# A change to a kernel

A Trainium2 kernel in raw Bass. Each change is traced through the code before it is run; then its result is given, and at the end why.

## The inputs

From the reference program:

~~~python
D_MODEL = 1024
BATCH = 1
SEQ = 256
DEPTH = 2
N_META = 16
ATT_BLOCK = 128
ATT_HEADS = 16
ATT_HEAD_DIM = 64
DN_HEADS = 8
DN_HEAD_DIM = 128
DN_CONV = 4
DN_CHUNK = 64
FFN_DIM = 2816
FFN_CONV = 3
N_ATTN_LAYERS = (DEPTH + 1) // 2
N_DN_LAYERS = DEPTH // 2
ATT_HD = ATT_HEADS * ATT_HEAD_DIM
DN_HD = DN_HEADS * DN_HEAD_DIM
ATT_IN = 4 * ATT_HD + ATT_HEADS
DN_IN = 4 * DN_HD + 2 * DN_HEADS
EPS = 1e-6
NEG = -1e30
N_A = DEPTH // 2
N_B = DEPTH - N_A
H_A = 16
NOPE_A = 64
ROPE_A = 32
V_A = 64
Q_LORA = 768
KV_LORA = 256
WIDTH_A = H_A * V_A
QBLOCK = 128
H_B = 16
HD_B = 64
WIDTH_B = H_B * HD_B
MOBA_BLOCK = 256
MOBA_TOPK = 3
QCHUNK = 8
THETA = 10000.0
LN_EPS = 1e-5
RMS_EPS = 1e-6
ALPHA = (2 * DEPTH) ** 0.25
BETA = (8 * DEPTH) ** (-0.25)
_drawn_inputs = setup_inputs
def setup_inputs(seed=0):
    out = dict(first_inputs(seed))
    for name, value in second_inputs(seed + 1).items():
        if name != "x":
            out[name + "_2"] = value
    return out
def setup_inputs(seed=0):
    import zlib
    import numpy as np
    out = dict(_drawn_inputs(seed))
    spreads = {}
    factors = {'mla_q_norm_2': 8.0, 'mla_kv_norm_2': 8.0}
    for name, (base, spread) in spreads.items():
        noise = np.random.default_rng([zlib.crc32(name.encode()), seed]).standard_normal(out[name].shape)
        drawn = base * np.exp(spread * noise) if base else spread * noise
        out[name] = __import__('jax').numpy.asarray(drawn.astype(out[name].dtype))
    for name, factor in factors.items():
        out[name] = (out[name] * factor).astype(out[name].dtype)
    return out
~~~

## The kernel

This version passes the check below. Parts that the changes do not touch are left out, as marked.

~~~python
# ... lines 1 to 4 stand in the diff
F32 = mybir.dt.float32
F32R = mybir.dt.float32r
ALU = mybir.AluOpType
ACT = mybir.ActivationFunctionType
AX = mybir.AxisListType.X
P = 128
D = 1024
KT = D // P
META = 16
SEQ = 256
T = META + SEQ
# ... lines 16 to 19 left out
DNH = 8
C = 96
NC = 3
TP = C * NC
PAD = TP - T
SLOTS = 3
LEVELS = 5
BASE = 8
HALF = 16
CHUNK = 8 * P
# ... lines 30 to 38 left out
def tables():
# ... lines 40 to 83 left out
    row = np.arange(P)[:, None]
# ... lines 85 to 99 left out
    at, where = 0, {}
# ... lines 101 to 109 left out
    at, where = 0, {}
# ... lines 111 to 113 left out
    return where, at
CHUNKS = {"attn": [8 * P] * 4, "out": [8 * P] * 4, "up": [8 * P] * 4, "down": [6 * P, 6 * P, 5 * P, 5 * P],
# ... lines 116 to 122 stand in the diff
KIND = {name: kind for name, kind, _ in STREAM}
UNITS = {name: n for name, _, n in STREAM}
PER = {name: len(CHUNKS[kind]) for name, kind, _ in STREAM}
EVERY = [(name, u, q) for name, _, n in STREAM for u in range(n) for q in range(PER[name])]
FIRST = {name: EVERY.index((name, 0, 0)) for name in KIND}
ROWS = ["post3", "lat", "ln_g1", "ln_b1", "ln_g2", "ln_b2"]
HALF_D = D // 2
class Steps:
# ... lines 131 to 136 left out
    def settle(self, upto=None):
        self.eng.wait_ge(self.sem, self.base + (self.n if upto is None else upto))
    def loop(self, start, stop, per, body):
        before = self.base + self.n
# ... lines 141 to 145 left out
def wait(eng, sem, value):
    if not isinstance(value, int) or value > 0:
        eng.wait_ge(sem, value)
def build(nc, x, table, params, rows, w, out):
# ... lines 150 to 152 left out
    with ctx:
        def sb(name, shape, rows=P):
            return ctx.enter_context(nc.sbuf_tensor(name, [rows, *shape], F32))
        def sem(name):
            return ctx.enter_context(nc.semaphore(name))
        banks = ctx.enter_context(nc.psum_tensor("banks", [P, 8, 512], F32))
        bank = [banks[:, i, :] for i in range(8)]
        ARENA = 73600
        X_AT, O_AT = ARENA, ARENA + 2 * 4 * KT * T
        SLAB = O_AT + 2 * 4 * KT * T
# ... lines 163 to 175 left out
        raw = sb("raw", [4, CHUNK])
# ... lines 177 to 179 left out
        m = sb("m", [KT, T])
        put_x, put_o = Place(X_AT, O_AT), Place(O_AT, SLAB)
        x_hi, x_lo = put_x("x_hi", [KT, T], dtype=F32R), put_x("x_lo", [KT, T], dtype=F32R)
        o_hi, o_lo = put_o("o_hi", [KT, T], dtype=F32R), put_o("o_lo", [KT, T], dtype=F32R)
        x_op, o_op = (x_hi, x_lo), (o_hi, o_lo)
# ... lines 185 to 192 stand in the diff
            rows, at, n = tcol[name]
            return tab[0:rows, at:at + n]
# ... lines 195 to 197 left out
        ident, ones, head_ones = tb("ident"), tb("ones"), tb("head_ones")
# ... lines 199 to 204 left out
        loaded = [sem(f"chunk{i}_loaded") for i in range(4)]
        hi_done, lo_done, chunk_used = sem("hi_done"), sem("lo_done"), sem("chunk_used")
# ... lines 207 to 226 left out
        gate, o_tmp = put("gate", [T]), put("o_tmp", [T])
# ... lines 228 to 237 left out
        put.at = rest
# ... lines 239 to 242 left out
        put.at = lat_at
# ... lines 244 to 270 left out
        put.at = 0
# ... lines 272 to 274 left out
        sel_r = put("sel_r", [HALF, P], dtype=F32R)
# ... lines 276 to 281 left out
        vb_all = put("vb_all", [DNH, NC, P], C)
        put.at -= 4 * DNH * TP
        v_all = put("v_all", [DNH, TP])
# ... lines 285 to 291 left out
        put_o.at = O_AT
# ... lines 293 to 295 left out
        sd_a, sd_b, sd_c = (put_o(n, [T], 64) for n in ("sd_a", "sd_b", "sd_c"))
# ... lines 297 to 305 stand in the diff
        NB = DNH * NC * BASE
        row_from = sq[0:C].rearrange("p s t -> p (s t)")[:, 0:(BASE - 1) * C]
        low, inv_b, part_b = q_raw[0:C, 0:NB], k_raw[0:C, 0:NB], th[0:C, 0:NB]
        neg_a = sb("neg_a", [1], 64)
        o_raw = kn_all
        dn = {n: sem("dn_" + n) for n in (
# ... lines 312 to 318 stand in the diff
        def slot(name, u, q):
            return chunk(name, u, q) % 4 if isinstance(u, int) else q
        def loads(name, u, q):
            return (chunk(name, u, q) // 4 + 1) * 16 if isinstance(u, int) else u * 16 + (FIRST[name] // 4 + 1) * 16
# ... lines 323 to 326 left out
        def split_hi(act, name, u, q):
            n, wd, at = chunk(name, u, q), chunk_width(name, q), slot(name, u, q)
            act.wait_ge(loaded[at], loads(name, u, q))
            if refilled(name, u, q):
                act.wait_ge(chunk_used, n - 3)
            nc.scalar.activation(w_hi[:, at, 0:wd], raw[:, at, 0:wd], ACT.Copy).then_inc(hi_done, 1)
        def split_lo(dve, name, u, q):
            n, wd, at = chunk(name, u, q), chunk_width(name, q), slot(name, u, q)
# ... lines 335 to 337 left out
        def split_after(eng, split, name, u, q):
            if not isinstance(u, int):
                split(eng, name, u + 1, q)
                return
            n = chunk(name, u, q) + 4
            if n < len(EVERY):
                split(eng, *EVERY[n])
        def weights_here(pe, name, u, q):
            pe.wait_ge(lo_done, chunk(name, u, q) + 1)
        def product(dst, q, w0, src, k, cols, first, last, m_cols=P):
            c0, c1 = cols
            hi, lo = w_hi[:, q, w0:w0 + m_cols], w_lo[:, q, w0:w0 + m_cols]
            nc.tensor.matmul(dst, hi, src[0][:, k, c0:c1], start=first, stop=False)
            nc.tensor.matmul(dst, hi, src[1][:, k, c0:c1], start=False, stop=False)
            return nc.tensor.matmul(dst, lo, src[0][:, k, c0:c1], start=False, stop=last)
        @block.sync
        def _(sp):
            half = KT // 2
            sp.dma_start(h[:, 0:half], x[:, 0:half]).then_inc(tokens_in[0], 16)
            sp.dma_start(tab[:, 0:early], table[:, 0:early]).then_inc(s_in, 16)
            sp.dma_start(par[:], params).then_inc(s_in, 16)
            sp.dma_start(h[:, half:], x[:, half:]).then_inc(tokens_in[1], 16)
            for name, kind, n in STREAM:
                def load(u):
                    w0 = 0
                    for q in range(PER[name]):
                        wd, at = chunk_width(name, q), slot(name, u, q)
                        if refilled(name, u, q):
                            sp.wait_ge(lo_done, chunk(name, u, q) - 3)
                        sp.dma_start(raw[:, at, 0:wd], w[name][u][:, w0:w0 + wd]).then_inc(loaded[at], 16)
                        w0 += wd
                def load_rows(dst, first):
                    at = ROWS.index(first) * D
                    sp.dma_start(dst[:, 0:2 * D], rows[:, at:at + 2 * D]).then_inc(rows_in[first], 16)
# ... lines 372 to 384 stand in the diff
                            sp.wait_ge(u_done, 8)
                            load_rows(m_flat, "ln_g1")
                elif name == "w_up1":
# ... lines 388 to 423 left out
        def sum_tile(pe, name, j, tiles, cols, static_j=None, where=7):
# ... lines 425 to 450 left out
        def rms_root(act, name, count, cols, dst, where=7, e="rms_row"):
# ... lines 452 to 459 left out
        def pre_norm_act(act, name, cols, h_base, between=None):
# ... lines 461 to 471 left out
        def keep_clock(count, at=0):
            for _ in range(count):
                nc.tensor.matmul(bank[at][:, 0:2 * P], ones_r, fixed_r[:, 0:2 * P], start=True, stop=True)
        def sums_pe(pe, name, tiles, cols, where=3):
# ... lines 476 to 648 left out
        def pe_project(pe, f, p):
# ... lines 650 to 693 left out
            def gates(part=range(KT)):
# ... lines 695 to 770 left out
        def attention_pe(pe):
            def step(p):
                first = isinstance(p, int) and p == 0
                queries, keys, sides, values, gates, turn_values = pe_project(pe, 0, p)
# ... lines 775 to 792 left out
        def late_attention_pe(pe, f):
            for p in range(PAIRS):
                queries, keys, sides, _, gates, _ = pe_project(pe, f, p)
# ... lines 796 to 963 left out
        def attention_dve(dve, st, f):
# ... lines 965 to 995 left out
            def norm(p, which):
                g = p + 8 * f
                raw, t_, dst, side, ready, bk = {
# ... lines 999 to 1077 left out
            def gates(p):
# ... lines 1079 to 1176 left out
        def ffn_pe(pe, f, after_first=None):
            cols = c0, c1 = ffn_span(f)
            name = f"w_up{f}"
            def unit(u, sides=(0, 1)):
# ... lines 1181 to 1201 left out
        def ffn_act(act, st, f, after_first=None):
# ... lines 1203 to 1220 left out
            def unit(u):
# ... lines 1222 to 1230 left out
        def ffn_dve(dve, st, f):
# ... lines 1232 to 1252 left out
            def unit(u):
# ... lines 1254 to 1258 left out
        def ffn_pool(pool, f):
            o0 = 0 if f == 0 else META
            def unit(u):
# ... lines 1262 to 1267 left out
            unit(0)
            with pool.Fori(1, FT // 2) as u:
                unit(u)
        def turn_at(n):
            h, left = divmod(n - DNH - 3, 3)
# ... lines 1273 to 1288 stand in the diff
                n_t = width(FULL)
                for g in range(GROUPS):
                    mm = nc.tensor.matmul(bank[7][ROW * g:ROW * (g + 1), 0:n_t], tb("two_of")[:, ROW - pos:2 * ROW - pos],
                                          (q_sq, k_sq)[which][:, g * n_t:(g + 1) * n_t],
                                          start=d == 0 and which == 0, stop=d == DNH - 1 and which == 1)
# ... lines 1294 to 1322 stand in the diff
                    pe.wait_ge(dn["rows"], 3)
                wait(pe, dn["qn"], h)
                wait(pe, dn["kn"], h)
                nc.tensor.matmul(bank[1][:, 0:T], sel_r[:, DNH + h, :], inv_r[:, 0, :], start=True, stop=True).then_inc(dn["bk"], 1)
                nc.tensor.matmul(bank[0][:, 0:T], sel_r[:, h, :], inv_r[:, 0, :], start=True, stop=True).then_inc(dn["bq"], 1)
            def spread_decay(h):
                if h == 0:
                    pe.wait_ge(dn["rows"], 3)
                    pe.wait_ge(dn["fixed"], 2)
                wait(pe, dn["dec"], h)
                gc_of = sum_gc_r[:, 0:C]
                nc.tensor.matmul(bank[5][0:C, 0:TP], gc_of, rows_d[:, h, :], start=True, stop=False)
                for c in range(NC):
                    cc = slice(c * C, (c + 1) * C)
                    nc.tensor.matmul(bank[5][0:C, cc], rows_d[:, h, cc], gc_neg_r[:], start=False, stop=False)
                nc.tensor.matmul(bank[5][0:C, 0:TP], ident_r[:], later_r[:], start=False, stop=True).then_inc(dn["diff"], 1)
# ... lines 1339 to 1349 stand in the diff
                pe.wait_ge(dn["qn"], h + 1)
                if h == 0:
# ... lines 1352 to 1358 stand in the diff
                    cc = slice(c * C, (c + 1) * C)
                    mm = nc.tensor.matmul(kq_psum[:, c, 0:2 * C], kn_all[:, h, cc], kq_all[:, h, :, cc], start=True, stop=True)
                mm.then_inc(dn["kk"], 1)
                wait(pe, dn["kt_out"], NC * h)
                for c in range(NC):
                    mm = nc.tensor.transpose(bank[2][0:C, c * P:(c + 1) * P], kn_all[:, h, c * C:(c + 1) * C], ident)
                mm.then_inc(dn["kt"], 1)
# ... lines 1366 to 1372 stand in the diff
                                          start=True, stop=True)
                mm.then_inc(dn["block"], 1)
# ... lines 1375 to 1380 stand in the diff
                    spread_norm(h + 1)
                    spread_decay(h + 1)
                prepare(h)
                if h:
# ... lines 1385 to 1403 stand in the diff
                if n < 2 * DNH:
# ... lines 1405 to 1407 left out
                wait(pe, dn["x_out"], n - DNH - 1)
# ... lines 1409 to 1434 left out
                mm.then_inc(dn["dd"], 1)
# ... lines 1436 to 1441 stand in the diff
                    mm = nc.tensor.transpose(bank[4 + n % 2][0:C, cc], src[:, n % DNH, cc], ident[0:C, 0:C])
# ... lines 1443 to 1448 stand in the diff
                if n >= LEVELS * DNH and n - 2 < LEVELS * DNH:
                    pe.wait_ge(dn["d_in"], (LEVELS - 1) * DNH)
                    keep_clock(4, 4)
                if DNH <= n - 2 < LEVELS * DNH:
                    update(n - 2)
                if TURN_FIRST + n - DNH < DNH:
                    turn(TURN_FIRST + n - DNH)
                if DNH <= n - 3 < (LEVELS - 1) * DNH:
# ... lines 1457 to 1466 stand in the diff
                if hd == 0:
# ... lines 1468 to 1473 left out
                mm.then_inc(dn["osum"], 1)
            for c in range(NC):
                cc = slice(c * C, (c + 1) * C)
                def first_half(hd):
                    g = c * DNH + hd
                    if c:
                        pe.wait_ge(dn["s_new"], g - DNH + 1)
                        wait(pe, dn["r"], g - 1 - DNH)
# ... lines 1482 to 1551 left out
        def dn_act(act, st):
# ... lines 1553 to 1557 left out
            def tap(d, which, dst):
                act.wait_ge(chunk_used, chunk("w_dn", d, which) + 1)
                nc.scalar.activation(dst[:, d, PAD:TP], dn_bank(d, which)[:, 0:T], ACT.Copy,
                                     scale=dn_conv_w(d, which, 3)).then_inc(dn["tap"], 1)
            def silu_sq(d, which, y, s):
                act.wait_ge(dn["conv"], 3 * d + which + 1)
                st(nc.scalar.activation(y[:, d, PAD:TP], y[:, d, PAD:TP], ACT.Silu))
                st.settle()
                wait(act, dn["ssq"], 2 * (d - 1) + which + 1)
                nc.scalar.activation(s[:, 0:T], y[:, d, PAD:TP], ACT.Square).then_inc(dn["sq"], 1)
            def project(d):
# ... lines 1569 to 1575 left out
                split_after(act, split_hi, "w_dn", d, 1)
                if last:
                    silu_sq(d, 1, kn_all, k_sq)
                    st(nc.scalar.activation(prime_out[:], eps["rms"], ACT.Sqrt))
# ... lines 1580 to 1597 stand in the diff
                nc.scalar.activation(root[:, 0:n_t], bank[7][:, 0:n_t], ACT.Sqrt, bias=eps["rms"]).then_inc(dn["root"], 1)
            def gate_columns():
                act.wait_ge(dn["bgt"], 1)
                nc.scalar.activation(bg_t[:], bank[3][0:C, 0:NC * 64], ACT.Copy).then_inc(dn["bgt_out"], 1)
# ... lines 1602 to 1614 stand in the diff
                st.settle()
                st(nc.scalar.activation(sd_b[bb], sd_a[bb], ACT.Exp, scale=-1.0))
                nc.scalar.activation(neg_a[bb], pr("a_log")[bb], ACT.Exp).then_inc(dn["negexp"], 1)
            def logarithm():
                st.settle()
                nc.scalar.activation(sd_a[bb], sd_b[bb], ACT.Ln, bias=ones[bb, 0:1]).then_inc(ln_done, 1)
            def fixed_operands():
                for c in range(NC):
                    st(nc.scalar.activation(later_r[:, c * C:(c + 1) * C], tb("later"), ACT.Copy))
                st.settle()
# ... lines 1625 to 1633 stand in the diff
                wait(act, dn["kt_out"], NC * (h - 1))
                nc.scalar.activation(dec[:, h % 2, :], bank[5][0:C, 0:TP], ACT.Exp).then_inc(dn["dec"], 1)
                act.wait_ge(dn["row"], h + 1)
                wait(act, dn["qd"], h - 1)
                st.settle()
                nc.scalar.activation(e_row[:, h % 2, :], bank[4][:, 0:TP], ACT.Exp).then_inc(dn["erow"], 1)
# ... lines 1640 to 1642 left out
            def key_copies(h):
                act.wait_ge(dn["kt"], h + 1)
                act.wait_ge(dn["dec"], h + 1)
                for c in range(NC):
                    nc.scalar.activation(kd_all[:, h, c, :], bank[2][0:C, c * P:(c + 1) * P], ACT.Copy,
# ... lines 1648 to 1653 stand in the diff
                    logarithm()
                if d == 3:
                    fixed_operands()
            for h in range(DNH):
# ... lines 1658 to 1667 stand in the diff
                    src, dst = lower(src, n // DNH), lower(dst, n // DNH)
# ... lines 1669 to 1676 stand in the diff
                        g = c * DNH + hd
# ... lines 1678 to 1683 left out
                    if 1 <= hd <= DNH:
                        g = c * DNH + hd - 1
                        act.wait_ge(dn["o"], g + 1)
                        nc.scalar.activation(o_raw[:, hd - 1, c * C:(c + 1) * C], bank[4 + (hd - 1) % 2][:, 0:C],
                                             ACT.Copy).then_inc(dn["o_out"], 1)
                    if c == NC - 1 and hd >= 2:
                        act.wait_ge(dn["o_out"], 2 * DNH + hd - 1)
                        wait(act, dn["osum"], hd - 3)
                        nc.scalar.activation(sq[:, hd % 2, TAIL[0]:T], o_raw[:, hd - 2, PAD + TAIL[0]:TP],
                                             ACT.Square).then_inc(dn["osq"], 1)
            act.wait_ge(dn["osum"], DNH)
            nc.scalar.activation(root[:, 0:width(TAIL)], bank[6][:, 0:width(TAIL)], ACT.Sqrt, bias=eps["rms"],
                                 scale=1.0 / P).then_inc(dn["oroot"], 1)
# ... lines 1697 to 1700 left out
        def dn_dve(dve, st):
            bb = slice(32, 40)
            small_splits(dve, split_lo, "w_beta_a")
            dve.wait_ge(chunk_used, chunk("w_beta_a", 0, 3) + 1)
            dve.wait_ge(dn["zero"], 1)
            nc.vector.tensor_scalar(sd_c[bb], bank[3][bb, 0:T], pr("dt_bias")[bb], None, ALU.add).then_inc(dn["raw"], 1)
            def conv(d, which, y):
                dve.wait_ge(dn["tap"], 3 * d + which + 1)
                for back in (1, 2, 3):
# ... lines 1710 to 1714 left out
                    else:
                        ins.then_inc(dn["conv"], 1)
            def project(d):
                last = d == DNH - 1
                conv(d, 0, qd_all)
                split_after(dve, split_lo, "w_dn", d, 0)
                conv(d, 1, kn_all)
                split_after(dve, split_lo, "w_dn", d, 1)
                if last:
                    inverses()
# ... lines 1725 to 1731 stand in the diff
                dve.wait_ge(ln_done, 2)
                st(nc.vector.scalar_tensor_tensor(sd_c[bb], sd_c[bb], 0.0, sd_a[bb], ALU.max, ALU.add))
                st.settle()
                st(nc.vector.tensor_scalar(g_pad[bb, PAD:TP], sd_c[bb], neg_a[bb], None, ALU.mult))
                st.settle()
# ... lines 1737 to 1740 left out
            def two_parts():
# ... lines 1742 to 1744 left out
                st.settle()
                st(nc.vector.tensor_copy(bg_two[0:64], rows_d[0:64, 0, :].bitcast(F32)))
                st(nc.vector.tensor_tensor(bg_two[64:128], bg[0:64], rows_d[0:64, 0, :].bitcast(F32), ALU.subtract))
            def own_rows():
# ... lines 1749 to 1758 stand in the diff
                dve.wait_ge(dn["root"], 1)
                st(nc.vector.reciprocal(rstd[:, 0:n_t], root[:, 0:n_t]))
                st.settle()
                st(nc.vector.tensor_copy(high, rstd[:, 0:n_t]))
                st.settle()
                st(nc.vector.scalar_tensor_tensor(both, high.bitcast(F32), tb("minus_low"), rstd[:, 0:n_t], ALU.mult, ALU.add))
                st.settle()
                nc.vector.tensor_tensor(grouped(inv_r[:, 0, :]), both.bitcast(F32).unsqueeze(1).to_broadcast([P, GROUPS, n_t]),
                                        tb("own_group").unsqueeze(2).to_broadcast([P, GROUPS, n_t]), ALU.mult).then_inc(dn["inv"], 1)
            def gate_factors():
                dve.wait_ge(dn["eg"], 1)
# ... lines 1770 to 1776 left out
            def prep(h):
                dve.wait_ge(dn["kk"], h + 1)
                dve.wait_ge(dn["dec"], h + 1)
                dve.wait_ge(dn["bgt_out"], 1)
# ... lines 1781 to 1787 left out
                nc.vector.tensor_tensor(qd_all[:, h, :], qd_all[:, h, :], e_row[:, h % 2, :], ALU.mult).then_inc(dn["qd"], 1)
                nc.vector.tensor_tensor(by_chunk(qk_all[:, h, :]), kq_psum[:, :, C:2 * C], by_chunk(dec[:, h % 2, :]), ALU.mult).then_inc(dn["qk"], 1)
            for d in range(DNH):
                project(d)
                if d == 3:
                    gates()
                if d == 4:
# ... lines 1795 to 1802 stand in the diff
                    normalise(h + 1)
                prep(h)
# ... lines 1805 to 1815 stand in the diff
                st(nc.vector.tensor_tensor(inv3[:, :, 0:k], inv3[:, :, 0:k], part3[:, :, 0:k], ALU.subtract))
                st.settle()
            def expand(n):
                full = d_in[:, n, :].rearrange("p (c b t) -> p c b t", c=NC, t=BASE)
                own = inv3[:, n * NC:(n + 1) * NC, :].unsqueeze(2).to_broadcast([C, NC, C // BASE, BASE])
# ... lines 1821 to 1824 left out
            for n in range(DNH, LEVELS * DNH + 2):
                if n < LEVELS * DNH:
                    lv = n // DNH
                    dve.wait_ge(dn["clear"], lv)
                    wait(dve, dn["dd"], n - DNH - 1)
# ... lines 1830 to 1839 left out
                if n > DNH + 1:
# ... lines 1841 to 1845 left out
                        nc.vector.tensor_tensor(old, old, sub_all(bank[2 + k % 2][lo, 0:TP], hi), ALU.subtract).then_inc(dn["d"], 1)
# ... lines 1847 to 1852 stand in the diff
                    dve.wait_ge(dn["ks"], g + 1)
                    dve.wait_ge(dn["u"], c * DNH + hd - 1)
                    dve.wait_ge(dn["vt_out"], DNH)
                    nc.vector.scalar_tensor_tensor(r_st[:, hd % 2, :], bank[hd % 2][0:C, 0:P], nbz[:, c, hd:hd + 1],
                                                   vb_all[:, hd, c, :], ALU.mult, ALU.add).then_inc(dn["r"], 1)
                def state(hd):
# ... lines 1859 to 1862 left out
                    else:
                        nc.vector.scalar_tensor_tensor(s_t[:, hd, :], s_t[:, hd, :], g_last[:, hd, c:c + 1],
# ... lines 1865 to 1871 stand in the diff
                    if hd < DNH and c:
# ... lines 1873 to 1879 left out
            dve.wait_ge(dn["oroot"], 1)
            n_t = width(TAIL)
            nc.vector.reciprocal(rstd[:, 0:n_t], root[:, 0:n_t]).then_inc(dn["oinv"], 1)
            dve.wait_ge(dn["ot"], DNH)
            for hd in range(DNH + 1):
                if hd < DNH:
                    dve.wait_ge(dn["ospread"], DNH if hd else 1)
                    b0, at = O_SPREAD[hd]
                    o_cols = grouped(o_gate[:, hd, TAIL[0]:T])
                    nc.vector.scalar_tensor_tensor(o_cols, o_cols, pr("o_gain"), banks[:, b0:b0 + 4, at:at + n_t],
                                                   ALU.mult, ALU.mult).then_inc(dn["onorm"], 1)
                if hd:
                    dve.wait_ge(dn["ohi"], hd)
# ... lines 1893 to 1908 left out
        TURN_FIRST = 4
# ... lines 1910 to 1917 left out
            return half_of(ap, lv, 0)
# ... lines 1919 to 1925 stand in the diff
                if n >= 4:
                    pool.wait_ge(dn["block"], n - 3)
                split = "p (c b t) -> p c b t"
                blocks_of = tb("own_block").unsqueeze(1).unsqueeze(3).to_broadcast([C, NC, C // BASE, BASE])
                nc.gpsimd.tensor_tensor(x_st[:, n % 4, :].rearrange(split, c=NC, t=BASE), a_tr[:, n, :].rearrange(split, c=NC, t=BASE),
                                        blocks_of, ALU.mult).then_inc(dn["pair"], 1)
            for lv in range(1, LEVELS):
                pool.wait_ge(dn["block"], DNH)
                if lv >= 3:
                    pool.wait_ge(dn["dd"], (lv - 2) * DNH)
                half = lv % 2 * 2
                nc.gpsimd.memset(x_st[:, half:half + 2, :], 0.0).then_inc(dn["clear"], 1)
# ... lines 1938 to 2307 left out
        def ln_dve(dve, st):
# ... lines 2309 to 2318 left out
            def low(t, n):
# ... lines 2320 to 2498 left out
        def _(pool):
# ... lines 2500 to 2505 left out
            nc.gpsimd.memset(v_all[:, :, 0:PAD], 0.0).then_inc(dn["zero"], 1)
# ... lines 2507 to 2512 left out
def lay_out(inp):
    f32 = np.float32
    def cols(wm, c0, n):
        b = wm[:, c0:c0 + n]
        return b.reshape(b.shape[0] // P, P, n).transpose(1, 0, 2).reshape(P, -1)
    def units(lists):
        return np.ascontiguousarray(np.stack([np.concatenate(x, 1) for x in lists])).astype(f32, copy=False)
    def outs(wm):
        return units([[cols(wm, (4 * u + q) * P, P) for q in range(4)] for u in range(2)])
    w = {}
    wa = inp["attn_w_in"][0]
# ... lines 2524 to 2530 stand in the diff
    for f in range(2):
        up, down = inp["ffn_w_up"][f], inp["ffn_w_down"][f]
        w[f"w_up{f}"] = units([[cols(up, half * FFN + (2 * u + r) * P, P) for r in range(2) for half in range(2)]
# ... lines 2534 to 2555 left out
        at, n = where[name]
# ... lines 2557 to 2583 left out
    rows = np.tile(np.concatenate([gain_rows[n].reshape(-1) for n in ROWS])[None, :], (P, 1)).astype(f32)
    return w, par, rows
def kernel(**inputs):
# ... lines 2587 to 2592 left out
    for name, a in tables().items():
        rows, at, n = table_columns()[0][name]
# ... lines 2595 to 2604 left out
~~~

## The check

Each version is built for the chip and then run in the instruction-level simulator with its race detector on. The run must end, and the outputs must be finite and agree with the reference within bounds. A version can fail by a data race, a semaphore race, a deadlock, NaN or inf, wrong values, a read of memory that it has not written, or a refusal by the build. The simulator fills memory that was never written with NaN and refuses most reads of bytes that still belong to an earlier tile.

## Change 1, to the kernel above

~~~diff
--- before.py
+++ after.py
@@ -1,4 +1,5 @@
 from contextlib import ExitStack
+import itertools
 import numpy as np
 import concourse.bass as bass
 from concourse import mybir
@@ -116,7 +117,8 @@
           "mla": [QL * P, QL * P, KVL * P, 8 * P], "qkg": [8 * P] * 3, "row": [D], "s16": [2 * 16 + 112] * 4,
           "s64": [2 * 64 + 64] * 4, "rope": [D]}
 STREAM = [("w_forget", "s16", 1), ("w_attn", "attn", PAIRS), ("w_attn_out", "out", 2), ("w_up0", "up", FT // 2),
-          ("w_down0", "down", KT), ("w_beta_a", "s64", 1), ("w_dn", "attn", DNH), ("w_dn_out", "out", 2),
+          ("w_down0", "down", KT), ("w_beta_a", "s64", 1), ("w_dn", "qkg", DNH), ("w_dn_gate", "row", DNH),
+          ("w_dn_out", "out", 2),
           ("w_up1", "up", FT // 2), ("w_down1", "row", FT), ("w_latent", "row", KT), ("w_k_rope", "rope", 1),
           ("w_mla_v", "row", KVL), ("w_mla", "mla", PAIRS), ("w_mla_out", "row", KT), ("w_moba_v", "row", KT),
           ("w_moba", "qkg", PAIRS), ("w_moba_out", "row", KT)]
@@ -185,8 +187,6 @@
         sq = sb("sq", [SLOTS, T])
         root = sb("root", [T])
         rstd = sb("rstd", [T])
-        root2 = sb("root2", [T])
-        rstd2 = sb("rstd2", [T])
         fixed_r = ctx.enter_context(nc.sbuf_tensor("fixed_r", [P, 2 * P], F32R))
         ones_r, sum_gc_r = fixed_r[:, 0:P], fixed_r[:, P:2 * P]
         def tb(name):
@@ -297,9 +297,9 @@
         put_o.at = inv_at
         inv_r = put_o("inv_r", [2, T], dtype=F32R)
         put_x.at = X_AT
-        x_st = put_x("x_st", [4, TP], C)
-        e_row, dec = put_x("e_row", [2, TP]), put_x("dec", [2, TP], C)
-        put_x.at -= 2 * 4 * 2 * TP
+        x_st = sb("x_st", [4, TP], C)
+        e_row = m[:].rearrange("p k t -> p (k t)")[:, 0:2 * TP].rearrange("p (a t) -> p a t", a=2)
+        dec = m[0:C].rearrange("p k t -> p (k t)")[:, 2 * TP:4 * TP].rearrange("p (a t) -> p a t", a=2)
         s_t = put_x("s_t", [DNH, P])
         r_st, u_st = put_x("r_st", [2, P], C), put_x("u_st", [2, P], C)
         o_gate = m
@@ -312,7 +312,7 @@
             "tap", "conv", "sq", "ssq", "root", "inv", "gate", "bq", "bk", "row", "diff", "kn", "qn", "vt", "vt_out",
             "kk", "qq", "kt", "kt_out", "dec", "erow", "at", "qk", "qd", "raw", "negexp", "fixed", "two", "rows", "bg", "bgt",
             "pair", "clear", "x", "x_out", "dd", "d", "t", "d_in", "ks", "r", "u", "u_out", "o", "o_out", "s_up", "s_new",
-            "osq", "osum", "row_used", "oroot", "ohi", "olo", "oinv", "onorm", "ospread", "zero", "pads", "bgt_out", "eg", "ot", "block", "low", "v_last", "gates", "rows8", "unit", "from")}
+            "osq", "osum", "row_used", "oroot", "ohi", "olo", "oinv", "onorm", "ospread", "zero", "pads", "bgt_out", "eg", "ot", "block", "low", "v_last", "rows8", "unit", "from")}
         block = ctx.enter_context(nc.Block())
         def chunk(name, u, q):
             return u * PER[name] + (FIRST[name] + q)
@@ -372,13 +372,14 @@
                 load(0)
                 if name == "w_attn":
                     sp.dma_start(tab[:, early:], table[:, early:kept]).then_inc(tables_in, 16)
-                if name == "w_dn_out":
+                if name == "w_dn_gate":
                     sp.wait_ge(sq_used, 5 * KT)
                     sp.dma_start(row_from, table[0:C, kept + 2 * SEQ:]).then_inc(dn["from"], 16)
+                if name == "w_dn_out":
                     sp.wait_ge(dn["ssq"], 2 * DNH)
                     sp.dma_start(q_sq[:, 0:SEQ], table[:, kept:kept + SEQ]).then_inc(mla_in, 16)
                     sp.dma_start(k_sq[:, 0:SEQ], table[:, kept + SEQ:kept + 2 * SEQ]).then_inc(mla_in, 16)
-                if FIRST[name] >= FIRST["w_down1"]:
+                if FIRST[name] >= FIRST["w_down1"] or name in ("w_dn", "w_dn_gate"):
                     for u in range(1, n):
                         load(u)
                         if name == "w_mla" and u == 2:
@@ -1273,16 +1274,41 @@
             return h if left == 0 and 0 <= h < DNH else None
         O_SPREAD = [(0, 0)] + [(4, n * width(TAIL)) for n in range(DNH - 1)]
         SPLIT_AT = (3, 6)
-        ROW_BANK = (7, 6, 5, 4, 2, 1, 0)
+        LOW_SPLITS = (9, 14, 17, 21, 25, 31)
+        ROW_PLACE = ((6, 256), (6, 128), (6, 0), (4, 0), (2, 0), (1, 0), (0, 0))
+        def sub_row(k):
+            b, at = ROW_PLACE[k - 1]
+            return bank[b][0:C, at:at + DNH * NC * k]
+        def gate_home(d):
+            if d == 0:
+                return bank[3][:, 512 - T:512]
+            return bank[5 if d == 1 else 7][:, 0:T]
+        STEP_TILES = {n: 2 if (n - DNH) % 5 == 0 else 1 for n in range(DNH, LEVELS * DNH)}
         def dn_bank(d, which):
             return bank[which + 4 * (d % 2)]
         def dn_pe(pe):
             def feature(d, which):
                 weights_here(pe, "w_dn", d, which)
-                dst = bank[3] if which == 3 else dn_bank(d, which)
                 for k in range(KT):
-                    mm = product(dst[:, 0:T], which, k * P, x_op, k, (0, T), k == 0, k == KT - 1)
+                    mm = product(dn_bank(d, which)[:, 0:T], slot("w_dn", d, which), k * P, x_op, k, (0, T), k == 0, k == KT - 1)
                 mm.then_inc(chunk_used, 1)
+            gate_next = itertools.count()
+            def gate_tiles(count):
+                for n in itertools.islice(gate_next, count):
+                    d, k = divmod(n, KT)
+                    if d == DNH:
+                        return
+                    if k == 0:
+                        weights_here(pe, "w_dn_gate", d, 0)
+                        if d == 1:
+                            pe.wait_ge(dn["dec"], DNH)
+                        if d == 2:
+                            pe.wait_ge(dn["qk"], DNH)
+                        if d > 2:
+                            pe.wait_ge(dn["gate"], d)
+                    mm = product(gate_home(d), slot("w_dn_gate", d, 0), k * P, x_op, k, (0, T), k == 0, k == KT - 1)
+                    if k == KT - 1:
+                        mm.then_inc(chunk_used, 1)
             def head_sum(d, which):
                 pos = d + DNH * which
                 pe.wait_ge(dn["sq"], 2 * d + which + 1)
@@ -1294,29 +1320,25 @@
                 mm.then_inc(dn["ssq"], 1)
             def turn_gates():
                 pe.wait_ge(dn["bg"], 2)
-                pe.wait_ge(dn["gate"], DNH - 2)
                 for c in range(NC):
                     mm = nc.tensor.transpose(bank[3][0:C, c * 64:(c + 1) * 64], bg[0:64, c * C:(c + 1) * C],
                                              ident[0:64, 0:64])
                 mm.then_inc(dn["bgt"], 1)
             def project(d):
-                for which in range(4):
-                    if which == 3:
-                        pe.wait_ge(dn["gate"], d) if d else pe.wait_ge(dn["raw"], 2)
-                    elif d >= 2:
+                for which in range(3):
+                    if d >= 2:
                         pe.wait_ge(dn["conv"], 3 * (d - 2) + which + 1)
-                    if d == DNH - 1 and which == 3:
-                        head_sum(d, 0)
-                        head_sum(d, 1)
-                        pe.wait_ge(dn["conv"], 3 * d + 2)
-                        spread_decay(0)
-                    if d == DNH - 2 and which == 3:
-                        pe.wait_ge(dn["bgt_out"], 1)
                     feature(d, which)
                     if d and which < 2:
                         head_sum(d - 1, which)
                     if d == DNH - 2 and which == 0:
                         turn_gates()
+            def last_head():
+                head_sum(DNH - 1, 0)
+                head_sum(DNH - 1, 1)
+                pe.wait_ge(dn["conv"], 3 * DNH - 1)
+                spread_decay(0)
+                gate_tiles(KT)
             def spread_norm(h):
                 if h == 0:
                     pe.wait_ge(dn["inv"], 1)
@@ -1339,11 +1361,11 @@
                 wait(pe, dn["erow"], h)
                 nc.tensor.matmul(bank[4][:, 0:TP], sum_gc_r, rows_d[:, h, :], start=True, stop=True).then_inc(dn["row"], 1)
             def turn_values(h):
-                wait(pe, dn["vt_out"], h - 1)
+                wait(pe, dn["vt_out"], h)
                 if h == DNH - 1:
                     pe.wait_ge(dn["v_last"], 1)
                 for c in range(NC):
-                    mm = nc.tensor.transpose(bank[6 + h % 2][0:C, c * P:(c + 1) * P], v_all[:, h, c * C:(c + 1) * C], ident)
+                    mm = nc.tensor.transpose(bank[6][0:C, c * P:(c + 1) * P], v_all[:, h, c * C:(c + 1) * C], ident)
                 mm.then_inc(dn["vt"], 1)
             def prepare(h):
                 pe.wait_ge(dn["kn"], h + 1)
@@ -1352,7 +1374,7 @@
                     pe.wait_ge(dn["conv"], 3 * DNH)
                     pe.wait_ge(dn["root"], 1)
                 if h == DNH - 1:
-                    keep_clock(6)
+                    gate_tiles(2)
                 wait(pe, dn["at"], h)
                 wait(pe, dn["qk"], h)
                 for c in range(NC):
@@ -1366,7 +1388,7 @@
             def compact(h):
                 pe.wait_ge(dn["pair"], h + 1)
                 if h == 0:
-                    pe.wait_ge(dn["gate"], DNH)
+                    pe.wait_ge(dn["bgt_out"], 1)
                 for c in range(NC):
                     n = (h * NC + c) * BASE
                     mm = nc.tensor.matmul(bank[3][0:C, n:n + BASE], x_st[:, h % 4, c * C:(c + 1) * C], tb("own_place"),
@@ -1375,6 +1397,7 @@
             small_pe(pe, "w_beta_a", bank[3][:, 0:T], 64)
             for d in range(DNH):
                 project(d)
+            last_head()
             spread_norm(0)
             for h in range(DNH):
                 if h + 1 < DNH:
@@ -1385,19 +1408,20 @@
                     compact(h - 1)
             pe.wait_ge(dn["kt_out"], NC * DNH)
             pe.wait_ge(dn["qn"], DNH)
-            keep_clock(8)
+            gate_tiles(3)
             pe.wait_ge(dn["at"], DNH)
             pe.wait_ge(dn["qk"], DNH)
             compact(DNH - 1)
+            gate_tiles(2)
             pe.wait_ge(dn["low"], 1)
             pe.wait_ge(dn["from"], 16)
             for k in range(BASE - 1, 0, -1):
-                nc.tensor.matmul(bank[ROW_BANK[k - 1]][0:C, 0:DNH * NC * k], row_from[:, (k - 1) * C:k * C],
+                nc.tensor.matmul(sub_row(k), row_from[:, (k - 1) * C:k * C],
                                  by_block(low)[:, :, 0:k], start=True, stop=True).then_inc(dn["rows8"], 1)
-            keep_clock(12, 3)
+            gate_tiles(7)
             pe.wait_ge(dn["clear"], 1)
-            for used, b in enumerate((3, 0, 1, 2)):
-                wait(pe, dn["row_used"], used)
+            for b in range(4):
+                pe.wait_ge(dn["gate"], 1) if b == 3 else pe.wait_ge(dn["row_used"], b + 1)
                 for c in range(NC):
                     nc.tensor.transpose(bank[b][0:C, c * C:(c + 1) * C], x_st[:, 2, c * C:(c + 1) * C], ident[0:C, 0:C])
             def x_of(n):
@@ -1436,6 +1460,8 @@
             def turn(n):
                 pe.wait_ge(dn["d"], n + 1)
                 wait(pe, dn["d_in"], n - 1)
+                if n == 1:
+                    pe.wait_ge(dn["gate"], 2)
                 for c in range(NC):
                     cc = slice(c * C, (c + 1) * C)
                     src = d_in if n < DNH else d_tr
@@ -1443,6 +1469,8 @@
                 mm.then_inc(dn["t"], 1)
             for n in range(TURN_FIRST):
                 turn(n)
+                if n in (0, TURN_FIRST - 1):
+                    gate_tiles(2)
             for n in range(DNH, LEVELS * DNH + 4):
                 if n < LEVELS * DNH:
                     x_of(n)
@@ -1457,10 +1485,7 @@
                     turn(n - 3)
                 if turn_at(n) is not None:
                     turn_values(turn_at(n))
-                elif n < 3 * DNH:
-                    turned = sum(turn_at(k) is not None for k in range(n))
-                    wait(pe, dn["vt_out"], turned - 1)
-                    keep_clock(1, 6 + turned % 2)
+                gate_tiles(STEP_TILES.get(n, 0))
             keep_clock(7, 4)
             def squares(hd):
                 pe.wait_ge(dn["osq"], hd + 1)
@@ -1580,18 +1605,14 @@
                     tap(d, 2, v_all)
                     norm_root()
                     exp_gates()
-                    act.wait_ge(chunk_used, chunk("w_dn", d, 3) + 1)
                     decays(0)
-                    nc.scalar.activation(o_gate[:, d, :], bank[3][:, 0:T], ACT.Copy).then_inc(dn["gate"], 1)
+                    split_after(act, split_hi, "w_dn", d, 2)
                     return
                 tap(d, 2, v_all)
                 silu_sq(d, 1, kn_all, k_sq)
                 split_after(act, split_hi, "w_dn", d, 2)
                 act.wait_ge(dn["conv"], 3 * d + 3)
                 st(nc.scalar.activation(v_all[:, d, PAD:TP], v_all[:, d, PAD:TP], ACT.Silu))
-                act.wait_ge(chunk_used, chunk("w_dn", d, 3) + 1)
-                nc.scalar.activation(o_gate[:, d, :], bank[3][:, 0:T], ACT.Silu).then_inc(dn["gate"], 1)
-                split_after(act, split_hi, "w_dn", d, 3)
             def norm_root():
                 act.wait_ge(dn["ssq"], 2 * DNH)
                 n_t = width(FULL)
@@ -1602,13 +1623,14 @@
             def exp_gates():
                 act.wait_ge(dn["bgt_out"], 1)
                 nc.scalar.activation(eg_t[:], bg_t[:, :, 32:40], ACT.Exp).then_inc(dn["eg"], 1)
-            def last_silus():
+            def gate_silu(d):
+                act.wait_ge(chunk_used, chunk("w_dn_gate", d, 0) + 1)
+                nc.scalar.activation(o_gate[:, d, :], gate_home(d), ACT.Silu).then_inc(dn["gate"], 1)
+            def last_value():
                 act.wait_ge(dn["conv"], 3 * DNH)
+                act.wait_ge(dn["tap"], 3 * DNH)
                 d = DNH - 1
-                act.wait_ge(dn["tap"], 3 * DNH)
                 nc.scalar.activation(v_all[:, d, PAD:TP], v_all[:, d, PAD:TP], ACT.Silu).then_inc(dn["v_last"], 1)
-                act.wait_ge(dn["gate"], DNH)
-                nc.scalar.activation(o_gate[:, d, :], o_gate[:, d, :], ACT.Silu).then_inc(dn["gates"], 1)
             def exponent():
                 act.wait_ge(dn["raw"], 2)
                 st(nc.scalar.activation(sd_a[bb], sd_c[bb], ACT.Abs))
@@ -1625,9 +1647,13 @@
                 nc.scalar.activation(ident_r[:], tb("ident_c"), ACT.Copy).then_inc(dn["fixed"], 1)
                 nc.scalar.activation(gc_neg_r[:], tb("sum_gc")[:, 0:C], ACT.Copy, scale=-1.0).then_inc(dn["fixed"], 1)
                 nc.scalar.activation(bg[0:8, PAD:TP], bg[0:8, PAD:TP], ACT.Sigmoid).then_inc(dn["bg"], 1)
+            def selectors(half):
+                rows = slice(DNH * half, DNH * (half + 1))
+                nc.scalar.activation(sel_r[:, rows, :], tb("own_half")[:, rows].unsqueeze(2).to_broadcast([P, DNH, P]),
+                                     ACT.Copy).then_inc(dn["rows"], 1)
             def value_copy(h):
                 act.wait_ge(dn["vt"], h + 1)
-                nc.scalar.activation(vb_all[:, h, :, :], bank[6 + h % 2][0:C, 0:NC * P], ACT.Copy).then_inc(dn["vt_out"], 1)
+                nc.scalar.activation(vb_all[:, h, :, :], bank[6][0:C, 0:NC * P], ACT.Copy).then_inc(dn["vt_out"], 1)
             def decays(h):
                 act.wait_ge(dn["diff"], h + 1)
                 wait(act, dn["qk"], h - 1)
@@ -1648,6 +1674,8 @@
                                          scale=dec[:, h % 2, (c + 1) * C - 1:(c + 1) * C]).then_inc(dn["kt_out"], 1)
             for d in range(DNH):
                 project(d)
+                if d in (1, 2):
+                    selectors(d - 1)
                 if d == 1:
                     exponent()
                 if d == 2:
@@ -1658,10 +1686,23 @@
                 if h + 1 < DNH:
                     decays(h + 1)
                 key_copies(h)
+            split_after(act, split_hi, "w_dn_gate", 0, 0)
             act.wait_ge(dn["block"], DNH)
             nc.scalar.activation(low, bank[3][0:C, 0:NB], ACT.Copy).then_inc(dn["low"], 1)
-            last_silus()
+            act.wait_ge(dn["qd"], DNH)
+            act.wait_ge(dn["kt_out"], NC * DNH)
+            st.settle()
+            gate_silu(0)
+            gate_silu(1)
+            silu_of = {1: 2, 10: 3, 16: 4, 23: 5, 30: 6}
+            split_of = {4: 1, 6: 2, 11: 3, 17: 4, 24: 5, 31: 6}
             for n in range((LEVELS - 1) * DNH):
+                if n in silu_of:
+                    gate_silu(silu_of[n])
+                if n in split_of:
+                    split_after(act, split_hi, "w_dn_gate", split_of[n], 0)
+                if n == 3:
+                    last_value()
                 act.wait_ge(dn["t"], n + 1)
                 src, dst = by_chunk(bank[4 + n % 2][0:C, 0:TP]), by_chunk((d_in if n >= DNH else d_tr)[:, n % DNH, :])
                 if n >= DNH:
@@ -1669,8 +1710,8 @@
                 nc.scalar.activation(dst, src, ACT.Copy).then_inc(dn["d_in"], 1)
                 if turn_at(n + 3) is not None:
                     value_copy(turn_at(n + 3))
-            for q in (2, 3):
-                split_hi(act, "w_dn_out", 0, q)
+            gate_silu(DNH - 1)
+            split_after(act, split_hi, "w_dn_gate", DNH - 1, 0)
             for c in range(NC):
                 for hd in range(DNH + (1 if c < NC - 1 else 2)):
                     if hd < DNH:
@@ -1725,7 +1766,6 @@
                 conv(d, 2, v_all)
                 if not last:
                     split_after(dve, split_lo, "w_dn", d, 2)
-                    split_after(dve, split_lo, "w_dn", d, 3)
             def gates():
                 dve.wait_ge(dn["negexp"], 1)
                 st(nc.vector.tensor_scalar(neg_a[bb], neg_a[bb], -1.0, None, ALU.mult))
@@ -1749,10 +1789,6 @@
                 st.settle()
                 nc.vector.tensor_tensor(rows_d[:], bg_two[:].unsqueeze(1).to_broadcast([P, DNH, TP]),
                                         tb("own_head").unsqueeze(2).to_broadcast([P, DNH, TP]), ALU.mult).then_inc(dn["rows"], 1)
-            def selectors(half):
-                rows = slice(DNH * half, DNH * (half + 1))
-                nc.vector.tensor_tensor(sel_r[:, rows, :], ones.unsqueeze(1).to_broadcast([P, DNH, P]),
-                                        tb("own_half")[:, rows].unsqueeze(2).to_broadcast([P, DNH, P]), ALU.mult).then_inc(dn["rows"], 1)
             def inverses():
                 n_t = width(FULL)
                 high, both = inv_r[:, 1, 0:n_t], inv_r[:, 1, n_t:2 * n_t]
@@ -1795,8 +1831,6 @@
                     two_parts()
                 if d == 5:
                     own_rows()
-                if d in (1, 2):
-                    selectors(d - 1)
             normalise(0)
             for h in range(DNH):
                 if h + 1 < DNH:
@@ -1805,11 +1839,12 @@
             st.settle()
             dve.wait_ge(dn["kt_out"], NC * DNH)
             gate_factors()
+            split_after(dve, split_lo, "w_dn", DNH - 1, 2)
             dve.wait_ge(dn["unit"], 1)
             inv3, part3 = by_block(inv_b), by_block(part_b)
             for k in range(BASE - 1, 0, -1):
                 dve.wait_ge(dn["rows8"], BASE - k)
-                row = bank[ROW_BANK[k - 1]][0:C, 0:DNH * NC * k].rearrange("p (n t) -> p n t", t=k)
+                row = sub_row(k).rearrange("p (n t) -> p n t", t=k)
                 nc.vector.tensor_tensor(part3[:, :, 0:k], inv3[:, :, k:k + 1].to_broadcast([C, DNH * NC, k]), row,
                                         ALU.mult).then_inc(dn["row_used"], 1)
                 dve.wait_ge(dn["row_used"], BASE - k)
@@ -1847,6 +1882,8 @@
                     else:
                         nc.vector.tensor_tensor(upper(by_chunk(d_tr[:, k % DNH, :]), lv), upper(by_chunk(d_tr[:, k % DNH, :]), lv),
                                                 upper(by_chunk(bank[2 + k % 2][0:C, 0:TP]), lv), ALU.subtract).then_inc(dn["d"], 1)
+                if n in LOW_SPLITS:
+                    split_after(dve, split_lo, "w_dn_gate", LOW_SPLITS.index(n), 0)
             for c in range(NC):
                 def residual(hd):
                     g = (c - 1) * DNH + hd
@@ -1865,7 +1902,7 @@
                                                        bank[6 + hd % 2][:, 0:P], ALU.mult, ALU.add).then_inc(dn["s_new"], 1)
                 def gated(hd):
                     dve.wait_ge(dn["o_out"], 2 * DNH + hd + 1)
-                    dve.wait_ge(dn["gates"], 1)
+                    dve.wait_ge(dn["gate"], hd + 1)
                     nc.vector.tensor_tensor(o_gate[:, hd, TAIL[0]:T], o_raw[:, hd, PAD + TAIL[0]:TP], o_gate[:, hd, TAIL[0]:T],
                                             ALU.mult).then_inc(dn["ot"], 1)
                 for hd in range(DNH + (2 if c < NC - 1 else 4)):
@@ -1919,7 +1956,6 @@
         def upper(ap, lv):
             return half_of(ap, lv, 1)
         def dn_pool(pool):
-            pool.wait_ge(chunk_used, chunk("w_dn", DNH - 1, 3) + 1)
             nc.gpsimd.tensor_copy(by_block(inv_b), tb("own_place").unsqueeze(1).to_broadcast([C, DNH * NC, BASE])).then_inc(dn["unit"], 1)
             for n in range(DNH):
                 pool.wait_ge(dn["at"], n + 1)
@@ -2524,7 +2560,8 @@
     w["w_attn"] = units([[cols(wa, s * D + p * P, P) for s in range(4)] for p in range(PAIRS)])
     w["w_attn_out"] = outs(inp["attn_w_out"][0])
     wd = inp["dn_w_in"][0]
-    w["w_dn"] = units([[cols(wd, s * D + p * P, P) for s in range(4)] for p in range(DNH)])
+    w["w_dn"] = units([[cols(wd, s * D + p * P, P) for s in range(3)] for p in range(DNH)])
+    w["w_dn_gate"] = units([[cols(wd, 3 * D + p * P, P)] for p in range(DNH)])
     w["w_dn_out"] = outs(inp["dn_w_out"][0])
     def wide(wm):
         return np.ascontiguousarray(wm.reshape(wm.shape[0] // P, P, D)).astype(f32, copy=False)
~~~

### Trace

1. Hunks in order.
- `itertools` is imported.
- STREAM: `w_dn` becomes "qkg" (3 chunks), and `w_dn_gate` ("row", 8 units) is added.
- `root2`/`rstd2` are dropped. `x_st` gets its own SBUF; `e_row` and `dec` move into `m`, which is also `o_gate`.
- Semaphore "gates" is dropped. SP loads are static for `w_dn` and `w_dn_gate`, and the `row_from` DMA moves earlier.
- PE: `ROW_PLACE` replaces `ROW_BANK`; `gate_home` uses banks 3, 5 and 7; gate tiles replace clock fillers; `turn_values` uses bank 6 only.
- ACT: `gate_silu`, `selectors` and `last_value`, with new split points.
- DVE: `LOW_SPLITS`, `sub_row`, and a wait on "gate" in `gated`.
- Pool: one wait removed. Layout: `wd` is split in two.

2. Chunk numbers. Earlier streams take 4+32+8+44+32+4 = 124, so `w_dn` is 124..147, the gates are 148..155 and `w_dn_out` starts at 156, as before (124+32). All three starts are 0 mod 4. Widths 8*P and D are both 1024.

3. Do the splits cover every chunk in order? On ACT, `project(7)` gives 149 to 151, then `split_after(... "w_dn_gate", 0, 0)` gives 152, `split_of` gives 153..158, and the tail gives 159. On DVE, 149 and 150 come in `project(7)`, 151 after `gate_factors`, and `LOW_SPLITS` gives 152..157. The remaining 158 and 159 fall where the old code also left them, in unprinted lines. The count agrees.

4. Gate tile count: 8 in `last_head`, then 2, 3, 2, 7, then 2 and 2 in the turns: 26. `STEP_TILES` gives 32+7 = 39. The total of 65 covers 64 tiles, and the 65th returns. The last tile, 63, is issued at n=38.

5. Can the new waits deadlock?
- Gate 1 (tile 8) waits dec 8, from `decays(7)` in ACT's h=6 trip, before which PE issued `spread_decay(7)`.
- Gate 3 starts after turn 3 and needs gate 3, meaning `gate_silu(2)` at ACT trip 1; tile 23 went out after turn 0.
- Gate 3 ends at n=12. Gate 4 at n=13 needs `gate_silu(3)` before ACT trip 10, whose previous trip needs turn 9, issued at n=12.
- Gate 6 ends at n=32. Gate 7 at n=33 needs silu 6 before trip 30; trip 29 uses turn 29 and value 7, both at n=32.
- Loads: chunk 152 waits lo_done 149 and split 152 waits chunk_used 149, both met after gate 0. Chunk 155 at ACT trip 11 needs chunk_used 152, gate 3.
No cycle appears.

6. `m` is shared by `e_row` (columns 0..575), `dec` (576..1151) and `o_gate` (272 each). Do gate writes hit live decay rows? `gate_silu(0)` and `(1)` end at 544, after `act.wait_ge(dn["qd"], DNH)`, kt_out and a settle. Gate 2 (544..815) enters `dec`, but its tiles waited `dn["qk"]` 8, the last DVE read, and ACT waits for their chunk. Closed.

7. `x_hi`/`x_lo` must live through the solve. `x_st` no longer overlays them. `s_t`, `r_st` and `u_st` still do, but they are written after "u" products that PE issues behind tile 63; the Trainium skill's TensorE page states that MATMULs start and complete in program order. Closed.

8. Bank 3: `gate_home(0)` is columns 240..511, while bg transposes and `compact` use 0..191. Gate 0 finishes accumulating within one call, so a later start flag clears bits, not its data. The transpose into bank 3 waits gate 1. Bank 5: gate 1 opens after dec 8, and `turn(1)` waits gate 2. Bank 7: gates 2 to 7 each wait for the previous silu, and values have left that bank. The later use of bank 7 by `bank[6 + hd % 2]` follows `u_out`, issued by ACT after `gate_silu(DNH - 1)`; the product lines are left out, but the operand `u_st` ties them.

9. "rows" now comes from two engines, ACT twice and DVE once. Its printed waits ask for 3, the whole sum, so no partial mix meets them. `sel_r` holds a broadcast of `own_half`, equal to the old ones times `own_half`.

10. Pool's removed wait protected `x_st` over `x_hi`, which has moved. The `inv_b` copy now starts earlier; `k_raw`'s placement is left out. Pool comes to it after `ffn_pool`, and nothing printed shows an open reader.

11. `ROW_PLACE`: k=7→bank 0, 6→1, 5→2, 4→4, then k=3 at (6,0), k=2 at (6,128), k=1 at (6,256). Widths 72, 48 and 24 are disjoint. PE issues all seven matmuls with no wait between them, each with `.then_inc(dn["rows8"], 1)`. DVE does `dve.wait_ge(dn["rows8"], BASE - k)` and reads `sub_row(k)`. For k=3 the wait is 5, which leaves matmuls 6 and 7 unordered, and both write bank 6 on the same 96 partitions. Does anything order them against the DVE read? PE's next DVE-dependent wait, `row_used`, follows all seven, and DVE waits no further count. For k=2 the wait is 6, leaving matmul 7 open too.

12. Before, each k had its own bank, so count 8-k sufficed. The Trainium skill's PSUM page says that a TensorE write and a VectorE read in one bank and quadrant collide even at disjoint columns, and that guarding goes by bank. The kernel's own shared-bank pattern agrees: `O_SPREAD` puts seven heads in banks 4..7, and DVE waits `DNH if hd else 1`, all writes, before the first shared read.

13. Would timing hide it? PE writes the last 72 columns quickly, while DVE must finish four dependent steps first, so actual overlap is unlikely. A check of overlap in time, or one by bytes, would stay quiet; a check of ordering by bank would not.

14. `row_used` for the transposes: b=0,1,2 wait 1,2,3, which are exactly the reads of banks 0,1,2. `turn_values(h)` waits `vt_out` h, right for a single bank. Both close.

15. Weighing: schedule, slots, liveness and counts hold. The only open pair is bank 6, PE writing k=2 and k=1 against DVE reading k=3, with no semaphore between them. The forecast is a PSUM bank race, with a pass possible if only real or byte overlap counts.

Verdict before the run: it fails with a data race (chance of passing: 47 in 100).

### Result

The version failed with a data race.

~~~text
PsumBankConflict: PSUM bank conflict (core 0): DVE READ(banks) and the earlier PE WRITE(banks) both use PSUM bank 6, partitions 0-31, and nothing orders them: the earlier instruction is PE instruction #3935 and engine DVE is only synchronized with PE instructions through #3933.
Prior Instruction I-3374 :  PE Matmult out=[dt.float32@banks_set+3328:[[4096, 96], [1, 24]]] in=[dt.float32@q_raw_set:[[272, 96], [8, 24]], dt.float32@sq_set:[[816, 96], [1, 96]]] start_tensor_calc=True stop_tensor_calc=True tile_size=(128, 128) tile_position=(0, 0)  update:S[dn_rows8]++1
Current Instruction I-11457 : DVE TensorTensor wait:S[dn_rows8]>=5 out=[dt.float32@th_set:[[272, 96], [8, 24], [1, 3]]] in=[dt.float32@k_raw_set+3:[[272, 96], [8, 24], [0, 3]], dt.float32@banks_set+3072:[[4096, 96], [1, 72]]] op=AluOpType.mult  update:S[dn_row_used]++1
~~~

## Trying a fix

Step 11 found this fault: wait 5 on `rows8` covers PE through #3933, the k=3 product, while #3935 is the k=1 write at element 3328, bank 6, offset 256. The DVE read at 3072 is k=3. Its k=2 read has the same gap.

~~~diff
--- before.py
+++ after.py
@@ -1844,5 +1844,5 @@
             inv3, part3 = by_block(inv_b), by_block(part_b)
             for k in range(BASE - 1, 0, -1):
-                dve.wait_ge(dn["rows8"], BASE - k)
+                dve.wait_ge(dn["rows8"], BASE - k if k > 3 else BASE - 1)
                 row = sub_row(k).rearrange("p (n t) -> p n t", t=k)
                 nc.vector.tensor_tensor(part3[:, :, 0:k], inv3[:, :, k:k + 1].to_broadcast([C, DNH * NC, k]), row,
~~~

For k = 7 to 4 each product has its own bank and the old count stays. From k = 3 on DVE waits for 7, the total of PE's increments, so all bank 6 writes precede its first read there. PE issues all seven without a DVE wait between them, so no deadlock arises. The risk is a later fault that this first stop hid, in left-out solve lines. Chance of passing: 70 in 100.

The patched version passed the check.

The run confirms that waiting for all seven `rows8` increments before the k=3 read satisfies the check; the patched version was not run on a chip. The patch cures the fault for k=3 and, through the same line, for k=2. It gives up only the overlap of the k=3 and k=2 steps with later bank 6 products; the packing and the gate tiles stay. The run reported no fault in bank 3.

## Why change 1 failed

The rule comes from the message and the Trainium skill's PSUM page: order by bank × quadrant, even for disjoint columns. In the kernel before the change, `ROW_BANK = (7, 6, 5, 4, 2, 1, 0)` gave each k its own bank, so `dve.wait_ge(dn["rows8"], BASE - k)` sufficed.

On a chip such an overlap raises `PSUM_COLLISION` and corrupts the read. DVE's four earlier dependent steps make overlap at k=3 unlikely, so harm is unclear (not run).

The trace in hindsight. Steps 11 and 12 decided it. Three details in the trace are false, and none changes the verdict. Step 15 calls the k=3 read the only open one, but the k=2 read was also open against the k=1 write, as step 11 had found. Step 11 calls `row_used` PE's next DVE-dependent wait, but `gate_tiles(7)` comes first and at gate 2 waits `dn["qk"]`, which DVE raises; that wait also follows all seven matmuls. Step 8 says gates 2 to 7 each wait for the previous silu, but gate 2 waits `dn["qk"]` and only gates 3 to 7 wait `dn["gate"]`; gate 2 is the first gate in bank 7. Recounted: 65 tile slots, last tile 63 at n=38, and chunk starts 124, 148 and 156 all hold.

Step 8 is incomplete: it never tested ACT's `gate_columns` read of bank 3 against gate 0's PE write. The change dropped the `pe.wait_ge(dn["bgt_out"], 1)` that stood before the old bank 3 feature at `d == DNH - 2`. The patched version passed without it, so another order likely covers the pair; which one depends on where `gate_columns` is called, and that is left out.

Step 3's last two splits and step 10's `k_raw` rested on left-out lines. The result settles step 13's doubt: the check orders by bank, not by bytes.

To carry over. When a change packs results that had separate PSUM banks into one, recount each reader's semaphore wait: it must cover every write to that bank, in the quadrants read, that PE can issue before waiting on the reader, not only the write of the columns read.
